# A change to a kernel

A Trainium2 kernel in Tile for eight cores. Each change is traced through the code before it is run; then its result is given, and at the end why.

## The inputs

From the reference program:

~~~python
D_MODEL = 1024
BATCH = 1
SEQ = 512
DEPTH = 2
HEAD_DIM = 64
N_HEADS = D_MODEL // HEAD_DIM
N_MIXERS = 2
N_RWKV = (DEPTH + 1) // 2
N_FOX = DEPTH // 2
RWKV_DECAY_LORA = 64
RWKV_AAA_LORA = 64
RWKV_GATE_LORA = 128
GN_EPS = 64e-5
Q_BLOCK = 128
N_EXPERTS = 16
N_GROUPS = 4
EXPERTS_PER_GROUP = N_EXPERTS // N_GROUPS
TOP_K = 2
D_EXPERT = 512
EXPERT_BLOCK = 128
LN_EPS = 1e-5
ALPHA = (2 * DEPTH) ** 0.25
BETA = (8 * DEPTH) ** -0.25
kernel_name = "hybrid_rwkv7_fox_sharedrouter_moe_deepnorm"
_drawn_inputs = setup_float32
def setup_float32(seed: int = 0) -> dict:
    key = jax.random.key(0)
    ks = jax.random.split(key, 32)
    D, H, N, L_A, L_B = D_MODEL, N_HEADS, HEAD_DIM, N_RWKV, N_FOX
    nrm = lambda i, shape, sc: jax.random.normal(ks[i], shape, jnp.float32) * sc
    unif = lambda i, shape: jax.random.uniform(ks[i], shape, jnp.float32)
    inv = D ** -0.5
    v_cols = jnp.concatenate([jnp.ones((2 * D,)), jnp.full((D,), BETA), jnp.ones((H,))]).astype(jnp.float32)
    return {
        "x": nrm(0, (BATCH, SEQ, D), 1.0),
        "rw_mix": unif(1, (L_A, 6, D)),
        "rw_wr": nrm(2, (L_A, D, D), inv),
        "rw_wk": nrm(3, (L_A, D, D), inv),
        "rw_wv": nrm(4, (L_A, D, D), inv * BETA),
        "rw_wo": nrm(5, (L_A, D, D), inv * BETA),
        "rw_w0": -6.0 + 5.0 * unif(6, (L_A, D)),
        "rw_w1": nrm(7, (L_A, D, RWKV_DECAY_LORA), inv),
        "rw_w2": nrm(8, (L_A, RWKV_DECAY_LORA, D), 0.1 * RWKV_DECAY_LORA ** -0.5),
        "rw_a0": nrm(9, (L_A, D), 0.1),
        "rw_a1": nrm(10, (L_A, D, RWKV_AAA_LORA), inv),
        "rw_a2": nrm(11, (L_A, RWKV_AAA_LORA, D), 0.1 * RWKV_AAA_LORA ** -0.5),
        "rw_g1": nrm(12, (L_A, D, RWKV_GATE_LORA), inv),
        "rw_g2": nrm(13, (L_A, RWKV_GATE_LORA, D), RWKV_GATE_LORA ** -0.5),
        "rw_kk": 0.85 + nrm(14, (L_A, D), 0.05),
        "rw_ka": 1.0 + nrm(15, (L_A, D), 0.05),
        "rw_rk": nrm(16, (L_A, H, N), 0.1),
        "rw_gn_g": 1.0 + nrm(17, (L_A, D), 0.02),
        "rw_gn_b": nrm(18, (L_A, D), 0.02),
        "fx_w_in": nrm(19, (L_B, D, 3 * D + H), inv) * v_cols,
        "fx_b_f": 3.0 + nrm(20, (L_B, H), 0.5),
        "fx_wo": nrm(21, (L_B, D, D), inv * BETA),
        "router_w": nrm(22, (D, N_EXPERTS), inv),
        "router_bias": nrm(23, (N_EXPERTS,), 0.01),
        "moe_w_gate": nrm(24, (DEPTH, N_EXPERTS, D, D_EXPERT), inv * BETA),
        "moe_w_up": nrm(25, (DEPTH, N_EXPERTS, D, D_EXPERT), inv * BETA),
        "moe_w_down": nrm(26, (DEPTH, N_EXPERTS, D_EXPERT, D), D_EXPERT ** -0.5 * BETA),
        "ln_g": 1.0 + nrm(27, (DEPTH, 2, D), 0.02),
        "ln_b": nrm(28, (DEPTH, 2, D), 0.02),
    }
def setup_float32(seed=0):
    import zlib
    import numpy as np
    out = dict(_drawn_inputs(seed))
    spreads = {}
    factors = {'rw_w1': 8.0,
     'rw_w2': 8.0,
     'rw_a0': 5.776,
     'rw_a1': 6.151,
     'rw_a2': 6.462,
     'rw_kk': 5.909,
     'rw_ka': 5.362,
     'rw_rk': 2.668,
     'rw_gn_g': 71.776,
     'rw_gn_b': 69.248,
     'fx_b_f': 32.328,
     'router_bias': 16.482}
    for name, (base, spread) in spreads.items():
        noise = np.random.default_rng([zlib.crc32(name.encode()), seed]).standard_normal(out[name].shape)
        drawn = base * np.exp(spread * noise) if base else spread * noise
        out[name] = __import__('jax').numpy.asarray(drawn.astype(out[name].dtype))
    for name, factor in factors.items():
        out[name] = (out[name] * factor).astype(out[name].dtype)
    return out
def setup_inputs():
    return {k: jnp.asarray(v).astype(jnp.bfloat16) for k, v in setup_float32(0).items()}
~~~

## The kernel

This version passes the check below. Parts that the changes do not touch are left out, as marked.

~~~python
import math
from contextlib import ExitStack
import numpy as np
import ml_dtypes
from concourse import mybir
import concourse.bass as bass
from concourse.kernels.custom_comms.mesh import tile_mesh_allgather_device, tile_mesh_alltoall_device
DBG = {}
DBGON = False
BF = mybir.dt.bfloat16
F32 = mybir.dt.float32
ALU = mybir.AluOpType
# ... lines 13 to 20 left out
def input_shard_spec():
    return {
        "x": (None, ALL8, None),
        "rw_wr": (None, None, ALL8),
        "rw_wk": (None, None, ALL8),
        "rw_wv": (None, None, ALL8),
        "rw_w0": (None, ALL8),
        "rw_w2": (None, None, ALL8),
        "rw_a0": (None, ALL8),
        "rw_a2": (None, None, ALL8),
        "rw_g2": (None, None, ALL8),
        "rw_kk": (None, ALL8),
        "rw_ka": (None, ALL8),
# ... lines 34 to 36 left out
    }
def _consts():
    i = np.arange(128)
    cols = {}
    parts = []
    pos = 0
    def add(name, a):
        nonlocal pos
        cols[name] = (pos, pos + a.shape[1])
        pos += a.shape[1]
        parts.append(a.astype(np.float32))
    up_strict = (i[:, None] < i[None, :]) * 1.0
    up_incl = (i[:, None] <= i[None, :]) * 1.0
    low1 = ((i[:, None] // 2 == i[None, :] // 2) & (i[:, None] > i[None, :])) * 1.0
    add("nups", -up_strict)
    add("xlow", -low1)
    add("xup", low1.T + np.eye(128))
    add("upi", up_incl)
    add("mask2", np.concatenate([up_strict, up_incl], 1))
    for b in (2, 4, 8, 16, 32, 64):
        ev = np.array([j for j in range(128) if (j // b) % 2 == 0])
        add("lv%d" % b, ((i[:, None] // b == ev[None, :] // b + 1) | (i[:, None] == ev[None, :])) * 1.0)
    add("hsel", np.stack([(i < 64) * 1.0, (i >= 64) * 1.0], 1))
    blk = i[:, None] // 64 == i[None, :] // 64
    add("cent", np.eye(128) - blk / 64.0)
    add("tri64", (blk & up_incl.astype(bool)) * 1.0)
    add("ntri64", (blk & up_incl.astype(bool)) * -1.0)
    add("ones64", blk * 1.0)
    add("c65", (i[:, None] % 64 == 0) * np.full((1, 8), 65.0))
    add("iota", np.broadcast_to(np.arange(1, 65)[None, :], (128, 64)))
    add("iotar", np.broadcast_to(65 - np.arange(1, 65)[None, :], (128, 64)))
    add("nbig", np.eye(128) * -30000.0)
    add("ones", np.ones((128, 128)))
    ea = np.float32(ml_dtypes.bfloat16(ALPHA))
    add("ea", np.eye(128) * ea)
    add("eb", np.eye(128) * (ALPHA - ea))
    add("negT", np.where(i[:, None] <= i[None, :], 0.0, -30000.0))
    add("neg", np.where(i[:, None] >= i[None, :], 0.0, -30000.0))
    return np.concatenate(parts, 1).astype(ml_dtypes.bfloat16), cols
def _eye():
    return np.concatenate([np.eye(128), np.stack([np.arange(128) < 64, np.arange(128) >= 64], 1) * 1.0, np.tile(np.arange(8)[None, :] > 0, (128, 1)) * 1.0], 1).astype(ml_dtypes.bfloat16)
def _consts32():
    i = np.arange(128)
    pair = ((i[:, None] % 64) == (i[None, :] % 64)) * 0.5
    return np.concatenate([pair, pair * np.where(i[:, None] < 64, 1.0, -1.0)], 1).astype(np.float32)
def kernel(tc, ins, outs):
    nc = tc.nc
    V, S, P, T, SP = nc.vector, nc.scalar, nc.gpsimd, nc.tensor, nc.sync
    out = outs[0]
    mm = T.matmul
    with tc.sbuf_pool(name="w", bufs=1) as wp, ExitStack() as es:
        def sb(shape, dt, name):
            return wp.tile(shape, dt, name=name)
        rp_cm = tc.sbuf_pool(name="r", bufs=1)
        rp = rp_cm.__enter__()
        pp_cm = tc.psum_pool(name="pr", bufs=4)
        pools = [pp_cm.__enter__()]
        def sr(shape, dt, name):
            return rp.tile(shape, dt, name=name)
        def ps(shape, dt=F32, name="ps", tag="ps"):
            return pools[-1].tile(shape, dt, name=name, tag=tag, bufs=2 if tag == "fl" else None)
        def dbg(name, tile_, shape, dt):
            if not DBGON:
                return
            d = nc.dram_tensor("dbg_" + name, list(shape), dt)
            SP.dma_start(out=d[tuple(slice(None) for _ in shape)], in_=tile_[:])
            DBG["dbg_" + name] = 1
        es.enter_context(tc.manual_schedule(engines={mybir.EngineType.SP}))
        cnp, cc = _consts()
        cdram = nc.inline_tensor(cnp, name="cbf")
        c32dram = nc.inline_tensor(_consts32(), name="cf32")
        e0dram = nc.inline_tensor(_eye(), name="ceye")
        C = sb([128, cnp.shape[1]], BF, "C")
        C32 = sb([128, 256], F32, "C32")
        E0 = sb([128, 138], BF, "E0")
        def c_(name):
            a, b = cc[name]
            return C[:, a:b]
        eye = E0[:, 0:128]
        hsel = E0[:, 128:130]
# ... lines 117 to 127 stand in the diff
        SP.dma_start(out=mix[:], in_=ins["rw_mix"][0].rearrange("j (p k) -> p j k", p=128))
        w1 = sr([128, 8, 64], BF, "w1")
        a1 = sr([128, 8, 64], BF, "a1")
        g1 = sr([128, 8, 128], BF, "g1")
        SP.dma_start(out=w1[:], in_=ins["rw_w1"][0].rearrange("(p k) n -> p k n", p=128))
        SP.dma_start(out=a1[:], in_=ins["rw_a1"][0].rearrange("(p k) n -> p k n", p=128))
        wk = sr([128, 8, 128], BF, "wk")
        wr = sr([128, 8, 128], BF, "wr")
        wv = sr([128, 8, 128], BF, "wv")
# ... lines 137 to 142 stand in the diff
        ET_ = mybir.EngineType
        ms_cm = tc.manual_schedule()
        ms_cm.__enter__()
        nhalf = sb([128, 8], F32, "nhalf")
        P.memset(nhalf[:], -0.5)
        epsc = sb([128, 1], F32, "epsc")
        P.memset(epsc[:], LN_EPS)
        zero = sr([128, 128], BF, "zero")
        P.memset(zero[:], 0.0)
        gneps = sr([128, 1], F32, "gneps")
        P.memset(gneps[:], GN_EPS)
        rst = sr([128, 4, 129], F32, "rst")
        P.memset(rst[:], 1.0)
        P.memset(rst[:, :, 0:1], 0.0)
        sg = sr([128, 4, 129], F32, "sg")
        P.memset(sg[:, :, 0:1], 0.0)
        regs = {}
        for v in (1, -1, 64, 8):
            regs[v] = T.alloc_register("pe_c%d" % (v + 1))
            T.reg_mov(regs[v], v)
        wregs = [T.alloc_register("pe_w%d" % i) for i in range(8)]
        pid_v = V.partition_id()
        flag = sr([128, 1], F32, "flag")
        V.tensor_copy(out=flag[:], in_=E0[:, bass.ds(pid_v + 130, 1)])
        eyeh = sr([128, 64], BF, "eyeh")
        V.tensor_copy(out=eyeh[0:64, :], in_=eye[0:64, 0:64])
        V.tensor_copy(out=eyeh[64:128, :], in_=eye[64:128, 64:128])
        def n4(t):
            return t.rearrange("p (n t) -> p n t", n=4)
        def b4(ap):
            return ap.unsqueeze(1).broadcast_to([128, 4, 128])
        def warm(n):
            pw = ps([128, 512], F32, "warm", "fl")
            for _ in range(n):
                mm(pw[:], lhsT=eye, rhs=zl[2, 0][:].rearrange("p n t -> p (n t)"), start=True, stop=True)
        def mixed(wt, j, n, name, eng):
# ... lines 179 to 185 stand in the diff
                zl[b, h] = sr([128, 4, 128], BF, "zl%d%d" % (b, h))
        def zl_fill(bs):
            for b in bs:
                for h in range(2):
                    P.tensor_copy(out=zl[b, h][:], in_=b4(eye))
        zl_fill((2, 4))
        pt = ps([128, 8, 64], BF, "pt")
        xl = sr([128, 8], BF, "xl")
# ... lines 194 to 201 stand in the diff
            how.tensor_tensor(out=w_b[:], in0=wt[:], in1=mix[:, j, :].unsqueeze(2).broadcast_to([128, 8, 128]), op=ALU.mult)
            return w_b
        def scaled_a(wt, w_b, name, eng):
            w_a = sr([128, 8, 128], BF, name + "a")
            eng.tensor_tensor(out=w_a[:], in0=wt[:], in1=w_b[:], op=ALU.subtract)
            return w_a, w_b
        x_cm = tc.collective(replica_groups=G8, shared_outs=[xa[:], lo_a[:], xla[:]], sems=4)
        xc = x_cm.__enter__()
        xc.remote_dma_broadcast_einops(xla[:].rearrange("p (r k) -> p r k", r=8), xl[:], remote_sem=xc.sems[3], repeat="R p f -> S p R f")
        for a in range(2):
# ... lines 212 to 219 stand in the diff
        V.scalar_tensor_tensor(out=xx[:, :, 0], in0=xla[:, bass.ds(((pid_v + 7) & 7) * 8, 8)], scalar=flag[:], in1=xown[:, :, 0], op0=ALU.mult, op1=ALU.subtract)
        a1b = mixed(a1, 4, 64, "a1b", P)
        zl_fill((8,))
        pl = ps([128, 64], F32, "pl")
        lora = ((pl[0:64, :], w1, w1b), (pl[64:128, :], a1, a1b))
        for o, w_, wb_ in lora:
# ... lines 226 to 231 stand in the diff
        lo_m = sr([128, 64], BF, "lo_m")
        S.activation(out=lo_m[0:64, :], in_=pl[0:64, :], func=ACT.Tanh)
# ... lines 234 to 243 stand in the diff
        x_cm.__exit__(None, None, None)
        tick1 = sr([128, 8], BF, "tick1")
        SP.dma_start(out=tick1[:], in_=lo_a[:, 7, 0:8])
        SP.dma_start(out=C[:], in_=cdram[:, :])
        SP.dma_start(out=pk[:, 4:5], in_=ins["rw_rk"].rearrange("o h n -> (h n) o"))
        g2 = sr([128, 128], BF, "g2")
        SP.dma_start(out=g2[:], in_=ins["rw_g2"][0])
        for j, n in ((5, "rw_gn_g"), (6, "rw_gn_b")):
            SP.dma_start(out=pk[:, j : j + 1], in_=ins[n].rearrange("o c -> c o"))
        wo = sb([128, 8, 1024], BF, "wo")
        SP.dma_start(out=wo[:], in_=ins["rw_wo"][0].rearrange("(k p) n -> p k n", p=128))
        wg, wu, wd = [], [], []
        for l in range(1):
            for e in range(2):
                a = sb([128, 8, 512], BF, "wg%d%d" % (l, e))
                b = sb([128, 8, 512], BF, "wu%d%d" % (l, e))
                c = sb([128, 4, 1024], BF, "wd%d%d" % (l, e))
                wg.append(a), wu.append(b), wd.append(c)
        pid_sp = SP.partition_id()
        def load_moe(l, es=(0, 1), parts="gud", gs=range(4)):
            for e in es:
                i = 2 * l + e
                for p_, t, n in (("g", wg, "moe_w_gate"), ("u", wu, "moe_w_up"), ("d", wd, "moe_w_down")):
                    if p_ not in parts:
                        continue
                    src = ins[n][l, bass.ds(pid_sp + 8 * e, 1)].rearrange("o (k p) n -> p (o k) n", p=128)
                    if t is wd:
                        for g in gs:
                            c0 = 512 * (g % 2) + 256 * (g // 2)
                            src = ins[n][l, bass.ds(pid_sp + 8 * e, 1), :, c0 : c0 + 256].rearrange("o (k p) n -> p (o k) n", p=128)
                            SP.dma_start(out=t[i][:, :, 256 * g : 256 * g + 256], in_=src)
                        continue
                    SP.dma_start(out=t[i][:], in_=src)
        load_moe(0, (0,))
        xres = sb([128, 512], BF, "xres")
        for h in range(2):
            SP.dma_start(out=xres[64 * h : 64 * h + 64, :], in_=ins["x"][0, :, 512 * h : 512 * h + 512])
        SP.dma_start(out=C32[:], in_=c32dram[:, :])
        gT = sb([128, 2, 2, 8], BF, "gT")
        for j, n in enumerate(("ln_g", "ln_b")):
            for l in range(2):
                SP.dma_start(out=gT[:, j, l, :].rearrange("p (h q) -> p h q", h=4), in_=ins[n][l, 0].rearrange("(h p q) -> p h q", h=4, q=2))
        rw = sb([128, 8, 16], BF, "rw")
        SP.dma_start(out=rw[:].rearrange("p (h q) n -> p h (q n)", h=4), in_=ins["router_w"].rearrange("(h p q) n -> p h (q n)", h=4, q=2))
        lnp = sb([128, 2, 4, 512], BF, "lnp")
        for j, n in enumerate(("ln_g", "ln_b")):
            for h in range(2):
                src = ins[n].rearrange("(o i) j f -> o (i j) f", o=1)[:, :, 512 * h : 512 * h + 512]
                SP.dma_start(out=lnp[64 * h : 64 * h + 64, j, :, :], in_=src.broadcast_to([64, 4, 512]))
        rb = sb([128, 16], BF, "rb")
        SP.dma_start(out=rb[:], in_=ins["router_bias"].rearrange("(o n) -> o n", o=1).broadcast_to([128, 16]))
        load_moe(0, (1,), "gu")
        wk_ = scaled_a(wk, wkb, "swk", V)
        wvb = scaled_b(wv, 3, "swv", P)
        wv_ = scaled_a(wv, wvb, "swv", P)
        zl_fill((16, 32, 64))
        pf = sr([128, 12], F32, "pf")
        V.tensor_scalar(out=pf[:, 0:2], in0=pk[:, 0:2], scalar1=0.5, scalar2=None, op0=ALU.mult)
        V.tensor_copy(out=pf[:, 2:3], in_=pk[:, 2:3])
        V.tensor_scalar(out=pf[:, 3:4], in0=pk[:, 3:4], scalar1=0.5, scalar2=None, op0=ALU.mult)
        V.tensor_scalar(out=pf[:, 4:5], in0=pk[:, 3:4], scalar1=-0.5, scalar2=1.0, op0=ALU.mult, op1=ALU.add)
        wr_ = scaled_a(wr, scaled_b(wr, 0, "swr", V), "swr", V)
        def proj(wts, name):
            p_ = ps([128, 512], F32, name, "fl")
            todo = []
            def one(k):
                mm(p_[:], lhsT=wts[0][:, k, :], rhs=xa[:, k // 4, :, k % 4, :], start=k == 0, stop=False, skip_group_check=True)
            def two(k):
                mm(p_[:, 1:449].rearrange("p (r t) -> p r t", t=64), lhsT=wts[1][:, k, :], rhs=xa[:, k // 4, 0:7, k % 4, :], start=False, stop=False, skip_group_check=True)
                mm(p_[:, 449:512], lhsT=wts[1][:, k, :], rhs=xa[:, k // 4, 7, k % 4, 0:63], start=False, stop=k == 7, skip_group_check=True)
            todo = [(one, k) for k in range(8)] + [(two, k) for k in range(8)]
            def go(n):
                for _ in range(min(n, len(todo))):
                    f, k = todo.pop(0)
                    f(k)
            return p_, go
        kps, kgo = proj(wk_, "kps")
        kgo(8)
        wps = ps([128, 8, 64], F32, "wps")
        mm(wps[:], lhsT=wa2[0:64, :], rhs=lo_a[0:64, :, :], start=True, stop=True)
# ... lines 324 to 327 left out
        S.activation(out=thw[:], in_=wps[:].rearrange("p r t -> p (r t)"), func=ACT.Tanh, bias=pf[:, 0:1], scale=0.5)
        tha = sr([128, 512], BF, "tha")
        S.activation(out=tha[:], in_=aps[:].rearrange("p r t -> p (r t)"), func=ACT.Tanh, bias=pf[:, 1:2], scale=0.5)
        V.tensor_scalar(out=sg[:, :, 1:129], in0=thw[:].rearrange("p (n t) -> p n t", n=4), scalar1=0.5, scalar2=0.5, op0=ALU.mult, op1=ALU.add)
        cum = sr([128, 4, 129], F32, "cum")
        V.tensor_tensor_scan(out=cum[:].rearrange("p n t -> p (n t)"), data0=rst[:].rearrange("p n t -> p (n t)"), data1=sg[:].rearrange("p n t -> p (n t)"), initial=0.0, op0=ALU.mult, op1=ALU.add)
        cm = sr([128, 4, 129], F32, "cm")
        V.tensor_tensor(out=cm[:], in0=cum[:], in1=cum[:, :, 64:65].broadcast_to([128, 4, 129]), op=ALU.subtract)
        kkr = sr([128, 4, 128], BF, "kkr")
        S.activation(out=kkr[:], in_=n4(kps[:]), func=ACT.Copy, scale=pf[:, 2:3])
        Pe = sr([128, 4, 129], BF, "Pe")
        S.activation(out=Pe[:], in_=cm[:], func=ACT.Exp, scale=-KAPPA)
        Pi = sr([128, 4, 128], BF, "Pi")
        S.activation(out=Pi[:], in_=cm[:, :, 1:129], func=ACT.Exp, scale=KAPPA)
# ... lines 342 to 344 left out
        S.activation(out=pm[:], in_=cum[:, :, 64], func=ACT.Exp, scale=-KAPPA)
        S.activation(out=pl_[:], in_=cm[:, :, 128], func=ACT.Exp, scale=-KAPPA)
        kkf = kkr[:].rearrange("p n t -> p (n t)")
        sq = sr([128, 512], BF, "sq")
        V.tensor_tensor(out=sq[:], in0=kkf, in1=kkf, op=ALU.mult)
        aa = sr([128, 512], BF, "aa")
        V.tensor_scalar(out=aa[:], in0=tha[:], scalar1=0.5, scalar2=0.5, op0=ALU.mult, op1=ALU.add)
        V.tensor_tensor(out=aa[:], in0=aa[:], in1=kkf, op=ALU.mult)
        pl2 = ps([128, 64], F32, "pl2")
        for j, (w_, r_) in enumerate(((g1, xown), (g1b, xx))):
            for k in range(8):
                mm(pl2[:], lhsT=w_[:, k, :], rhs=r_[:, k, :], start=j + k == 0, stop=j * k == 7, skip_group_check=True)
        lo_t = sr([128, 64], F32, "lo_t")
        S.activation(out=lo_t[:], in_=pl2[:], func=ACT.Tanh, scale=0.5)
# ... lines 359 to 361 left out
        def tpose(src, tag="ps", ns=range(4)):
            pt = ps([128, 4, 128], BF, "pt", tag)
            for n in ns:
                T.transpose(out=pt[:, n, :], in_=src[:, n, :], identity=eye)
            return pt
# ... lines 367 to 371 left out
        V.tensor_scalar(out=r2[:], in0=ssp[:], scalar1=1e-24, scalar2=None, op0=ALU.max)
        V.reciprocal(out=r2[:], in_=r2[:])
        kkn = sr([128, 4, 2, 64], BF, "kkn")
        V.tensor_tensor(out=kkn[:], in0=pkt[:].rearrange("p n (h j) -> p n h j", h=2), in1=r2[:].unsqueeze(3).broadcast_to([128, 4, 2, 64]), op=ALU.mult)
# ... lines 376 to 380 left out
        V.tensor_tensor(out=bT[:], in0=n4(aa[:]), in1=Pi[:], op=ALU.mult)
        pkn = ps([128, 4, 128], BF, "pt")
        for n in range(4):
            T.transpose(out=pkn[:, n, :], in_=kkn[:, n].rearrange("p h j -> p (h j)"), identity=eye)
        V.tensor_scalar(out=lo_s[:], in0=lo_t[:], scalar1=0.5, scalar2=0.5, op0=ALU.mult, op1=ALU.add)
        gc.remote_dma_broadcast_einops(lo_g[:], lo_s[:], remote_sem=gc.sems[0], repeat="R p f -> S p R f")
        KR = sr([128, 4, 2, 128], BF, "KR")
        V.tensor_tensor(out=KR[:, :, 0, :], in0=pkn[:], in1=Pe[:, :, 0:128], op=ALU.mult)
        rgo(3)
        t1 = sr([128, 512], BF, "t1")
        V.tensor_scalar(out=t1[:], in0=tha[:], scalar1=pf[:, 3:4], scalar2=pf[:, 4:5], op0=ALU.mult, op1=ALU.add)
# ... lines 392 to 400 left out
        S.copy(out=rsb[:], in_=rps[:])
        for h in range(2):
# ... lines 403 to 408 left out
            if h == 0:
# ... lines 410 to 412 left out
                P.tensor_tensor(out=kT[:], in0=n4(kmod[:]), in1=Pi[:], op=ALU.mult)
        rkm = sr([128, 512], BF, "rkm")
        P.tensor_tensor(out=rkm[:], in0=rsb[:], in1=kmod[:], op=ALU.mult)
        V.tensor_tensor(out=KR[:, :, 1, :], in0=n4(rsb[:]), in1=Pe[:, :, 1:129], op=ALU.mult)
# ... lines 417 to 442 left out
        P.tensor_copy(out=pf[:, 5:7], in_=pk[:, 5:7])
        P.tensor_scalar(out=blk[:], in0=c_("ones64"), scalar1=pk[:, 4:5], scalar2=None, op0=ALU.mult)
        P.tensor_tensor(out=dsc[:], in0=pl_[:, 0:3], in1=pm[:, 1:4], op=ALU.mult)
# ... lines 446 to 458 left out
        def gram_b_ev(h, half, dve=False):
# ... lines 460 to 466 left out
            (V if dve else P).tensor_tensor(out=o, in0=raw[:], in1=m_, op=ALU.mult)
# ... lines 468 to 473 left out
        def gram_q_ev(h):
            raw = sr([128, 4, 128], BF, "rawq%d" % h)
            S.copy(out=raw[:], in_=held["q", h][:])
            P.tensor_tensor(out=QT[h][:], in0=raw[:], in1=b4(c_("upi")), op=ALU.mult)
# ... lines 478 to 510 left out
        def bonus_gate():
            S.activation(out=bonT[:], in_=bonT[:], func=ACT.Identity, bias=pf[:, 6:7])
            P.tensor_tensor(out=AT_[:], in0=bonT[:], in1=gT_[:], op=ALU.mult)
# ... lines 514 to 524 left out
        def router_w():
            P.tensor_tensor(out=gw[:].rearrange("p a b k n -> p (a b) k n"), in0=rw[:].unsqueeze(1).broadcast_to([128, 4, 8, 16]), in1=gT[:].rearrange("p a b k -> p (a b) k").unsqueeze(3).broadcast_to([128, 4, 8, 16]), op=ALU.mult)
# ... lines 527 to 559 left out
                py = ps([128, 4, 64], F32, "py")
# ... lines 561 to 584 left out
        S.mul(out=GT[:], in_=held["gate"][:].rearrange("p r t -> p (r t)"), mul=pf[:, 5:6])
# ... lines 586 to 601 left out
        V.tensor_scalar(out=ST[:, 0, :], in0=pcs[:, 0, :], scalar1=dsc[:, 0:1], scalar2=None, op0=ALU.mult)
        AT = sr([128, 2, 64], BF, "AT")
        V.tensor_tensor(out=AT[:], in0=pa[:], in1=eyeh[:].unsqueeze(1).broadcast_to([128, 2, 64]), op=ALU.add)
        V.tensor_tensor(out=Cs[:, 1:3], in0=pcs[:, 1:3], in1=dsc[:, 1:3].unsqueeze(2).broadcast_to([128, 2, 64]), op=ALU.mult)
# ... lines 606 to 629 left out
        def y_out(p):
            y = yp[:, :, 2 * p : 2 * p + 2, :].rearrange("p h n i -> p n h i")
            V.tensor_tensor(out=yt[p][:], in0=y, in1=ss[p][:].unsqueeze(3).broadcast_to([128, 2, 2, 64]), op=ALU.mult)
            held["y", p] = ps([128, 256], BF, "pt")
# ... lines 634 to 646 left out
        warm(1)
        y_last(1)
        state(2)
        warm(1)
# ... lines 651 to 654 left out
        S.activation(out=ss[0][:], in_=ss[0][:], func=ACT.Ln, scale=1.0 / 64, bias=gneps[:])
        y_stats(1)
        S.activation(out=ss[0][:], in_=ss[0][:], func=ACT.Exp, scale=-0.5)
# ... lines 658 to 663 left out
        S.copy(out=cw[:], in_=pw[:])
        warm(3)
# ... lines 666 to 669 left out
        warm(5)
# ... lines 671 to 674 left out
        SP.dma_start(out=tick2[:], in_=yrecv[:, 7, 0:8])
# ... lines 676 to 683 left out
        for pc in range(2):
            zp = ps([128, 256], F32, "zp")
            for j, n in enumerate(("ea", "eb")):
# ... lines 687 to 707 left out
        V.tensor_scalar(out=rb5[:], in0=rb[:], scalar1=0.5, scalar2=None, op0=ALU.add)
# ... lines 709 to 713 left out
        def warm2(n):
            pw = ps([128, 512], F32, "warm")
# ... lines 716 to 723 left out
        def wo_stage(recv, w_, res):
            ln_start()
            zps = [residual_mm(res, pc) for pc in range(2)]
            for pc in range(2):
                zp = zps[pc]
                for k in range(8):
                    for h in range(2):
                        c0 = 512 * h + 256 * pc
                        mm(zp[64 * h : 64 * h + 64, :], lhsT=recv[:, k, :], rhs=w_[:, k, c0 : c0 + 256], start=False, stop=k == 7, skip_group_check=True)
            return zps
        def to_T(src, dst, pc, strided=False):
            pt = ps([128, 2, 128], BF, "pt")
            for jj in range(2):
                j = 2 * pc + jj
                T.transpose(out=pt[:, jj, :], in_=src[:, 256 * pc + jj : 256 * pc + 256 : 2] if strided else src[:, 128 * j : 128 * j + 128], identity=eye)
            S.copy(out=dst[:].rearrange("p (h j) t -> p j h t", h=2)[:, 2 * pc : 2 * pc + 2] if strided else dst[:, pc].rearrange("p (h j) t -> p j h t", h=2), in_=pt[:].rearrange("p j (h t) -> p j h t", h=2))
# ... lines 740 to 742 left out
        def layer_norm(zps, ln, send=None, route=False):
# ... lines 744 to 764 left out
            if route:
                P.tensor_tensor(out=vr[:, 0:1], in0=vr[:, 0:1], in1=nhalf[:, 0:1], op=ALU.pow)
# ... lines 767 to 780 left out
            for pc, cs in enumerate(halves):
# ... lines 782 to 786 left out
            for pc, cs in enumerate(halves):
# ... lines 788 to 843 left out
        def moe(l, ln, zps, after):
# ... lines 845 to 875 left out
            P.tensor_scalar(out=wb[:, 0:2], in0=wi[:], scalar1=32.5, scalar2=None, op0=ALU.is_lt)
            P.tensor_scalar(out=wb[:, 3:5], in0=wi[:], scalar1=16.5, scalar2=None, op0=ALU.is_lt)
            P.tensor_tensor(out=wb[:, 2:3], in0=wb[:, 0:1], in1=wb[:, 1:2], op=ALU.mult)
            P.tensor_scalar(out=wint[:, 2:7], in0=wb[:], scalar1=-511.0, scalar2=512.0, op0=ALU.mult, op1=ALU.add)
            P.tensor_scalar(out=wint[:, 7:8], in0=wb[:, 0:1], scalar1=-255.0, scalar2=256.0, op0=ALU.mult, op1=ALU.add)
# ... lines 881 to 900 left out
            for e, name in enumerate(("iota", "iotar")):
# ... lines 902 to 904 left out
            for e in range(2):
                i = 2 * l + e
                def hid_mm(j, g, k):
                    p_, w_ = banks[j % 2][g], (wu if g else wg)[i]
                    lhsT = w_[:, k, 128 * j : 128 * j + 128]
# ... lines 910 to 946 left out
            with tc.collective(replica_groups=G8, shared_outs=[big[0][:]], sems=4) as cc_:
                def down(po, q, e, c0, n):
                    ep = q // 2
                    for j in range(4):
# ... lines 951 to 956 left out
                        if sr_ is not None:
# ... lines 958 to 964 left out
                pt = ps([128, 4, 64], BF, "pt")
                for q in range(4):
                    T.transpose(out=pt[:, q, :], in_=own[:, q].rearrange("p c t -> p (c t)"), identity=eye[0:64, 0:64])
                S.copy(out=PB[:], in_=pt[:])
                for pc in range(2):
                    for q in range(4):
# ... lines 971 to 985 left out
                        for i, (pp, qa, qb) in enumerate(pieces):
                            if (pp, qb) == (pc, q + 1):
                                cc_.remote_dma_broadcast_einops(precv[pc][:, qa:qb].rearrange("p q f -> p (q f)"), psend[pc][:, qa:qb].rearrange("p q f -> p (q f)"), remote_sem=cc_.sems[i], rearrange="R (S t) f -> S (R t) f")
                for i, (pp, qa, qb) in enumerate(pieces):
# ... lines 990 to 1001 left out
        def prefetch(ga):
            tick = sl_([64, 16], BF, "tick")
            SP.dma_start(out=tick[:], in_=ga[0:64, 7, 0:16])
            for j in range(3):
                SP.dma_start(out=wqk[:, :, 128 * j : 128 * j + 128], in_=ins["fx_w_in"][0, :, bass.ds(pid_sp * 128 + 1024 * j, 128)].rearrange("(k p) n -> p k n", p=128))
            SP.dma_start(out=wff[:], in_=ins["fx_w_in"][0, :, 3072:3088].rearrange("(k p) n -> p k n", p=128))
            SP.dma_start(out=bfb[:], in_=ins["fx_b_f"][0:1, :].broadcast_to([128, 16]))
# ... lines 1009 to 1011 left out
        SP.dma_start(out=tick4[:], in_=big[0][:, 7, 0:8])
# ... lines 1013 to 1022 left out
        P.memset(c3[:], 0.0)
        P.memset(c3[:, :, 32::64], -1.0)
        P.memset(mxp[:], 0.0)
        P.memset(va[:, :, :, 64:65], 1.0)
        for h in range(2):
            b = 64 - 64 * h
            P.memset(qh[h][b : b + 32, :], 1.0)
            P.memset(qh[h][b + 32 : b + 64, :], 0.0)
# ... lines 1031 to 1037 left out
        P.memset(rst2[:], 1.0)
        cl = sl_([128, 4, 2], F32, "cl")
        nl3 = sl_([128, 3, 16], BF, "nl3")
        P.memset(tot[:], 0.0)
# ... lines 1042 to 1053 left out
        V.tensor_tensor(out=uf[:], in0=pf_[:], in1=bfb[:], op=ALU.add)
        V.scalar_tensor_tensor(out=ua[:], in0=uf[:], scalar=-1.0, in1=uf[:], op0=ALU.mult, op1=ALU.max)
        S.activation(out=ua[:], in_=ua[:], func=ACT.Exp, scale=-1.0)
        S.activation(out=ua[:], in_=ua[:], func=ACT.Ln, bias=1.0)
        V.scalar_tensor_tensor(out=nl[:], in0=uf[:], scalar=0.0, in1=ua[:], op0=ALU.min, op1=ALU.subtract, reverse1=True)
        V.tensor_copy(out=nl3[:, 0], in_=nl[:])
        V.tensor_tensor(out=nl[:], in0=nl[:], in1=nl3[:, 0], op=ALU.subtract)
        V.tensor_copy(out=nl3[:, 1], in_=nl[:])
        V.tensor_tensor(out=nl3[:, 2], in0=nl[:], in1=nl3[:, 1], op=ALU.subtract)
        warm2(4)
        f_.wait_inc(f_.sems[0], 16, acquire=[hTa[:, 0]])
        pk = ps([128, 8, 64], F32, "p_")
# ... lines 1066 to 1070 left out
        qkv_mm(pk, 1, KA)
# ... lines 1072 to 1075 left out
        V.tensor_copy(out=ncs[:].rearrange("p s j h -> p j s h"), in_=pcs[:].rearrange("p j (s h) -> p j s h", h=2))
# ... lines 1077 to 1082 left out
        qkv_mm(pk, 1, KB)
# ... lines 1084 to 1086 left out
        SP.dma_start(out=tick3[:], in_=nlr[:, 7, 0, :])
        load_moe(1, (0,), "d", (3,))
        SP.dma_start(out=fwo[:], in_=ins["fx_wo"][0].rearrange("(k p) n -> p k n", p=128))
# ... lines 1090 to 1094 left out
        V.tensor_copy(out=c3[:, :, 0::64], in_=clr)
        V.tensor_tensor(out=cr[:], in0=clr, in1=c3[:, :, 0::64], op=ALU.subtract)
        V.tensor_copy(out=c3[:, :, 1::64], in_=cr[:])
        V.tensor_tensor(out=c3[:, :, 2::64], in0=cr[:], in1=c3[:, :, 1::64], op=ALU.subtract)
# ... lines 1099 to 1103 left out
        S.copy(out=kh[0][0:64, :], in_=fl(pk[0:64]))
        S.copy(out=kh[1][64:128, :], in_=fl(pk[64:128]))
        V.tensor_copy(out=kh[0][64:128, :], in_=fl(pct[64:128]))
        V.tensor_copy(out=kh[1][0:64, :], in_=fl(pct[0:64]))
# ... lines 1108 to 1159 left out
        def o_T(i):
            pt = ps([128, 2, 128], BF, "pt")
            for a in range(2):
                T.transpose(out=pt[:, a, :], in_=pos[i][:, a].rearrange("p h v -> p (h v)"), identity=eye)
            S.copy(out=osend[:, 2 * i - 2 : 2 * i + 2, :], in_=pt[:].rearrange("p a (s t) -> p (a s) t", s=2))
# ... lines 1165 to 1187 left out
        V.tensor_copy(out=vT[:], in_=fl(pv[:]))
# ... lines 1189 to 1206 left out
        V.tensor_copy(out=va[:, :, :, 0:64], in_=pvt[:].rearrange("p n (h v) -> p n h v", h=2))
# ... lines 1208 to 1225 left out
        SP.dma_start(out=tick5[:], in_=orecv[:, 7, 0:8])
# ... lines 1227 to 1232 left out
        with tc.collective(replica_groups=G8, shared_outs=[oall], sems=2) as cc_:
            layer_norm(zps, 3, lambda pc, h4b: cc_.remote_dma_broadcast_einops(oall[:, pc], h4b[:, 256 * pc : 256 * pc + 256], remote_sem=cc_.sems[pc], repeat="R p f -> S p R f"))
            fin.__exit__(None, None, None)
            for pc in range(2):
                cc_.wait_inc(cc_.sems[pc], 16, acquire=[oall[:, pc]])
                for h in range(2):
                    c0 = 512 * h + 256 * pc
                    dst = out[0].rearrange("(r t) f -> t r f", r=8)[:, :, c0 : c0 + 256]
                    (SP if h else S).dma_start(out=dst, in_=oall[64 * h : 64 * h + 64, pc])
~~~

## The check

Each version is built for the chip and then run in the instruction-level simulator with its race detector on. The run must end, and the outputs must be finite and agree with the reference within bounds. A version can fail by a data race, a semaphore race, a deadlock, NaN or inf, wrong values, a read of memory that it has not written, or a refusal by the build. The simulator fills memory that was never written with NaN and refuses most reads of bytes that still belong to an earlier tile. Tile gives a tile its slot at its first write; tiles of one tag take their slots in the order in which the code first writes them, while other ready work may be reordered; a deadlock over slots is found when the kernel is built.

## Change 1, to the kernel above

~~~diff
--- before.py
+++ after.py
@@ -117,11 +117,11 @@
         xo_n = sr([64, 1024], BF, "xo_n")
         S.dma_start(out=xo_n[:], in_=ins["x"][0])
         pk = sr([128, 8], BF, "pk")
-        for j, n in enumerate(("rw_w0", "rw_a0", "rw_kk", "rw_ka")):
-            S.dma_start(out=pk[:, j : j + 1], in_=ins[n].rearrange("o c -> c o"))
         wa2 = sr([128, 128], BF, "wa2")
         S.dma_start(out=wa2[0:64, :], in_=ins["rw_w2"][0])
         S.dma_start(out=wa2[64:128, :], in_=ins["rw_a2"][0])
+        for j, n in enumerate(("rw_w0", "rw_a0")):
+            (SP if j > 1 else S).dma_start(out=pk[:, j : j + 1], in_=ins[n].rearrange("o c -> c o"))
         tc.keep_in_program_order(S.preload_act_table_set("exp_and_others"))
         SP.dma_start(out=E0[:], in_=e0dram[:, :])
         mix = sr([128, 6, 8], BF, "mix")
@@ -137,6 +137,8 @@
         def wload(t, n):
             SP.dma_start(out=t[:], in_=ins[n][0].rearrange("(p k) n -> p k n", p=128))
         wload(wk, "rw_wk")
+        for j, n in ((2, "rw_kk"), (3, "rw_ka")):
+            SP.dma_start(out=pk[:, j : j + 1], in_=ins[n].rearrange("o c -> c o"))
         lo_a = sr([128, 8, 64], BF, "lo_a")
         lo_g = sr([128, 8, 64], BF, "lo_g")
         xown = sr([128, 8, 64], BF, "xown")
@@ -179,7 +181,6 @@
             w_b = sr([128, 8, n], BF, name)
             eng.tensor_tensor(out=w_b[:], in0=wt[:], in1=mix[:, j, :].unsqueeze(2).broadcast_to([128, 8, n]), op=ALU.mult)
             return w_b
-        w1b = mixed(w1, 1, 64, "w1b", V)
         zl = {}
         for b in (2, 4, 8, 16, 32, 64):
             for h in range(2):
@@ -194,8 +195,8 @@
         xla = sr([128, 64], BF, "xla")
         for k in range(8):
             T.transpose(out=pt[:, k, :], in_=xo_n[:, k::8], identity=eye[0:64, 0:64])
+        V.tensor_copy(out=xown[:], in_=pt[:])
         V.tensor_copy(out=xl[:], in_=pt[:, :, 63])
-        V.tensor_copy(out=xown[:], in_=pt[:])
         xa = sr([128, 2, 8, 4, 64], BF, "xa")
         def scaled_b(wt, j, name, how):
             w_b = sr([128, 8, 128], BF, name + "b")
@@ -212,8 +213,7 @@
             xc.remote_dma_broadcast_einops(xa[:, a].rearrange("p r k t -> p r (k t)"), xown[:, 4 * a : 4 * a + 4].rearrange("p k t -> p (k t)"), remote_sem=xc.sems[2 * a], repeat="R p f -> S p R f")
         tick0 = sr([128, 8], BF, "tick0")
         SP.dma_start(out=tick0[:], in_=xown[:, 7, 0:8])
-        wload(wr, "rw_wr")
-        SP.dma_start(out=g1[:], in_=ins["rw_g1"][0].rearrange("(p k) n -> p k n", p=128))
+        w1b = mixed(w1, 1, 64, "w1b", V)
         xx = sr([128, 8, 64], BF, "xx")
         V.tensor_tensor(out=xx[:, :, 1:64], in0=xown[:, :, 0:63], in1=xown[:, :, 1:64], op=ALU.subtract)
         xc.wait_inc(xc.sems[3], 16, acquire=[xla[:]])
@@ -226,6 +226,8 @@
             for k in range(8):
                 mm(o, lhsT=w_[:, k, :], rhs=xown[:, k, :], start=k == 0, stop=False, skip_group_check=True)
         for o, w_, wb_ in lora:
+            if w_ is a1:
+                warm(2)
             for k in range(8):
                 mm(o, lhsT=wb_[:, k, :], rhs=xx[:, k, :], start=False, stop=k == 7, skip_group_check=True)
         warm(3)
@@ -234,10 +236,12 @@
         S.copy(out=lo_m[64:128, :], in_=pl[64:128, :])
         xc.remote_dma_broadcast_einops(lo_a[:], lo_m[:], remote_sem=xc.sems[1], repeat="R p f -> S p R f")
         wkb = scaled_b(wk, 2, "swk", V)
-        g1b = mixed(g1, 5, 128, "g1b", P)
         tickv = sr([128, 8], BF, "tickv")
         SP.dma_start(out=tickv[:], in_=lo_m[:, 0:8])
+        wload(wr, "rw_wr")
+        SP.dma_start(out=g1[:], in_=ins["rw_g1"][0].rearrange("(p k) n -> p k n", p=128))
         wload(wv, "rw_wv")
+        g1b = mixed(g1, 5, 128, "g1b", P)
         for a in range(2):
             xc.wait_inc(xc.sems[2 * a], 16, acquire=[xa[:, a]])
         xc.wait_inc(xc.sems[1], 16, acquire=[lo_a[:]])
~~~

### Trace

1. The hunks in order.
 (a) `pk` columns 0 and 1 are loaded on S, now after `wa2`.
 (b) Columns 2 and 3 are loaded on SP after `wload(wk, "rw_wk")`.
 (c) `w1b` is removed from before the `zl` loop.
 (d) The copies into `xown` and `xl` swap on V.
 (e) `wr` and `g1` loads leave the place after `tick0`; `w1b` is made there.
 (f) `warm(2)` enters the second `lora` loop: tag "fl", 2 buffers, one bank each.
 (g) `wr` and `g1` loads come after `tickv`; `g1b` follows `wload(wv, "rw_wv")`.

2. Is every `pk` column still written? The S loop runs j=0 (`rw_w0`) and j=1 (`rw_a0`). `(SP if j > 1 else S)` therefore always picks S. The SP loop takes explicit pairs (2, `rw_kk`) and (3, `rw_ka`). Columns 0 to 3 get the same vectors as before; all four inputs are sharded over eight, 1024/8 = 128 values, one per partition. The first printed read is `V.tensor_scalar(out=pf[:, 0:2], in0=pk[:, 0:2], ...)`, then columns 2 and 3, far below. These are ordinary tile dependencies, for which Tile emits the semaphores.

3. Do the S and SP loads of `pk` collide? Each destination is `pk[:, j : j + 1]`, 2 bytes per partition at offsets 0, 2, 4, 6. No two name the same byte, so no ordering between the two queues is needed for the access patterns. The Trainium skill's DMA page notes a read-modify-write below 512 B as a line-rate matter; it states no loss between neighbouring plain writes.

4. `w1b`: does anything read it before the new place? Its reader is `lora = ((pl[0:64, :], w1, w1b), ...)`, below both the new line and `a1b`. `mixed` is defined above. `w1` and `mix` are loaded on SP before `wk`. Under `tc.manual_schedule()` V now runs xown copy, xl copy, w1b, the two writes of `xx`. The xown copy waits for PE transposes, which need `xo_n` and `E0`, neither from `w1b`. No cycle arises.

5. The swapped copies both only read `pt`. The `xl` broadcast on `sems[3]` and the `xa` broadcasts on `sems[0]` and `sems[2]` stand after both copies, so they send written data. No increment or wait was altered: `sems[3]`, then `sems[0]`, `sems[2]`, `sems[1]`, each waited at 16.

6. `warm(2)`: by hand, the first trip of the second loop has `w_` = `w1`, so `w_ is a1` is false and eight matmuls add into `pl[0:64]`. The second trip matches; two matmuls with `start=True` go into a [128, 512] F32 tile, 2048 bytes, exactly one bank. Could that `start=True` clear `pl`'s bits? By the Trainium skill's PSUM page the zero region is one bank, and `pl` has tag "ps", another live tile, hence another bank. The eight `a1b` matmuls then accumulate in `pl[64:128]` with bits intact.

7. Is the operand of that warm written? It reads `zl[2, 0]`, filled whole by `zl_fill((2, 4))` on P, earlier than `a1b` in P's order. `eye` is `E0[:, 0:128]`, loaded. Slots: this warm takes one "fl" slot, `warm(3)` the next, `kps` a further one. The warm tiles have no reader, so their releases depend only on PE matmuls that finish in order. PE never waits for a later instruction of its own, and no slot deadlock follows.

8. Can the moved loads hang? SP order is now `tick0`, `tickv`, `wr`, `g1`, `wv`. `tickv` waits for `lo_m`, which waits for `pl`, which needs `w1b`, `a1b`, `xown`, `xx`; `xx` column 0 needs `xla` on `sems[3]`. None needs `wr`, `g1` or `wv`. The chain runs one way across the eight cores too: each sends `xl` and `lo_m` without `g1`.

9. Is `g1` read before its load? `g1b = mixed(g1, 5, 128, "g1b", P)` is traced after the `g1` load, so it depends on it. P then holds at `g1b` until SP reaches `g1`; the `lo_a` broadcast is traced before `g1b`, so the send that peers need cannot be stuck behind it. `wr` is first read by `scaled_b(wr, 0, "swr", V)`, and `g1` by PE for `pl2`, both later. `wkb` needs only `wk`.

10. Space: no tile is added to pool "r", and "fl" keeps two buffers. New operands use the same forms as existing ones, legal by the rules: DMA into SBUF, PE into PSUM.

11. No fault was found. The riskiest access is the late `g1` load read by P; the line order `SP.dma_start(out=g1[:], ...)` before `g1b`, with `lo_m` independent of it, closes it. How the collective issues its waits is not printed, a small residue. The forecast is a pass.

Verdict before the run: it passes the check (chance of passing: 91 in 100).

### Result

The version passed the check.

## Why change 1 passed

A near version read memory that it had not written, or went out of bounds:

~~~text
concourse.bass_interp.WorkerFailure: Worker process crashed during simulation: 1 (exit code 1), 2 (exit code 1), 3 (exit code 1), 4 (exit code 1), 6 (exit code 1), 7 (exit code 1)
Worker 1 raised RuntimeError: Attempt to read data for sbuf tensor g1_122 (id: 15) accessed memory that's uninitialized
(The other workers' errors are in this exception's `raised`, and on stderr.)
~~~

From that version to this one:

~~~diff
--- before.py
+++ after.py
@@ -237,5 +237,4 @@
         xc.remote_dma_broadcast_einops(lo_a[:], lo_m[:], remote_sem=xc.sems[1], repeat="R p f -> S p R f")
         wkb = scaled_b(wk, 2, "swk", V)
-        g1b = mixed(g1, 5, 128, "g1b", P)
         tickv = sr([128, 8], BF, "tickv")
         SP.dma_start(out=tickv[:], in_=lo_m[:, 0:8])
@@ -243,4 +242,5 @@
         SP.dma_start(out=g1[:], in_=ins["rw_g1"][0].rearrange("(p k) n -> p k n", p=128))
         wload(wv, "rw_wv")
+        g1b = mixed(g1, 5, 128, "g1b", P)
         for a in range(2):
             xc.wait_inc(xc.sems[2 * a], 16, acquire=[xa[:, a]])
~~~

The easiest place to break was `g1b`. The change moves the load `SP.dma_start(out=g1[:], ...)` from after `tick0` to after `tickv`, and `g1b = mixed(g1, 5, 128, "g1b", P)` reads `g1` at once through `in0=wt[:]`. Tile records a dependency on writes traced before the read; a write that the code makes later gives that read nothing to wait for. This version puts `g1b` after the `g1` load and after `wload(wv, "rw_wv")`, so the read waits for the data.

The near version differs only in that line: `g1b` stood before `tickv`, above the only printed load of `g1`. Its run stopped with "Attempt to read data for sbuf tensor g1_122 ... accessed memory that's uninitialized". The message names the tensor and not the reader; only the place of `g1b` differs between the two versions, so the reader is the `tensor_tensor` in `mixed`. The rule comes from the code order together with that message.

The wait closes no cycle: `tickv` needs `lo_m`, which is built from `w1b`, `a1b`, `xown` and `xx`, none of which needs `g1`.

The trace in hindsight. The forecast was right. Step 9 decided it: `g1b` is traced after the `g1` load. The near version's message confirms that step. Two of its clauses are inexact: the first reader of `g1` is `g1b` on P and not PE for `pl2`, and `wkb` reads `mix` besides `wk`, which SP loads earlier; the closing holds.

Step 7 has one false count: "`warm(3)` the next, `kps` a further one". Tag "fl" has `bufs=2`, so the third tile reuses the first one's slot, after matmuls on PE that nothing later blocks; the closing holds.

The doubt left in step 11 on how waits are issued is settled: `wait_inc` here only declares a count, and later accesses of the acquired buffers wait for it. Step 9's claim that P sends before `g1b` rests on collective code that is not printed. Step 3's neighbouring 2-byte `pk` writes from two queues were not run on a chip; the simulator pass does not settle them.

To carry over. When a change moves a load later in the code, check that every reader of that tile is still traced after it, and that the wait this adds does not feed back into what the load's queue stands behind.
